# A change to a kernel

A Trainium2 kernel in raw Bass. Each change is traced through the code before it is run; then its result is given, and at the end why.

## The inputs

From the reference program:

~~~python
D_MODEL = 1024
BATCH = 1
SEQ = 512
DEPTH = 2
DEC_BATCH = 8
DEC_SEQ = 4
PAST_LEN = 1024
PAGE_SIZE = 128
N_ATTN_LAYERS = (DEPTH + 1) // 2
N_CONV_LAYERS = DEPTH // 2
A_WIDTH = D_MODEL // 2
HD_A = 64
H_A = A_WIDTH // (2 * HD_A)
DK_A = 2 * HD_A
DV_A = 2 * HD_A
B_WIDTH = D_MODEL - A_WIDTH
CONV_B_WIDTH = 31
C_WIDTH = D_MODEL
CONV_C_WIDTH = 3
IN_EVEN = 3 * A_WIDTH + 2 * B_WIDTH
N_GROUPS = 4
EXPERTS_PER_GROUP = 8
N_EXPERTS = N_GROUPS * EXPERTS_PER_GROUP
TOP_K_IN_GROUP = 2
F_EXPERT = 512
MOE_BLOCK = 128
Q_BLOCK = 128
ALIBI_MAX = 8.0
EPS = 1e-6
NEG_BIG = -1e30
kernel_name = 'hybrid_diffattn_conformer_shortconv_hmoe_step'
~~~

The reference program's inputs, by name, type and shape:

~~~text
x_prompt: float32 [1, 512, 1024]
x_sample: float32 [8, 4, 1024]
cache_k: float32 [1, 80, 128, 4, 128]
cache_v: float32 [1, 80, 128, 4, 128]
state_conv_b: float32 [1, 8, 30, 512]
state_conv_c: float32 [1, 8, 2, 1024]
page_table: int32 [8, 8]
c_prompt: float32 [1, 1024]
c_sample: float32 [8, 1024]
norm_mix_g: float32 [2, 1024]
norm_ffn_g: float32 [2, 1024]
w_ada: float32 [2, 1024, 6144]
b_ada: float32 [2, 6144]
w_in_a: float32 [1, 1024, 2560]
q_norm_g: float32 [1, 2, 64]
k_norm_g: float32 [1, 2, 64]
lam_q1: float32 [1, 64]
lam_k1: float32 [1, 64]
lam_q2: float32 [1, 64]
lam_k2: float32 [1, 64]
subln_g: float32 [1, 128]
convb_w: float32 [1, 31, 1, 512]
convb_b: float32 [1, 512]
convb_ln_g: float32 [1, 512]
convb_ln_b: float32 [1, 512]
w_out_a: float32 [1, 1024, 1024]
w_in_c: float32 [1, 1024, 3072]
convc_w: float32 [1, 3, 1, 1024]
w_out_c: float32 [1, 1024, 1024]
w_group: float32 [2, 1024, 4]
b_group: float32 [2, 4]
w_router: float32 [2, 1024, 32]
b_router: float32 [2, 32]
w_gate_up: float32 [2, 32, 1024, 1024]
w_down: float32 [2, 32, 512, 1024]
~~~

## The kernel

This version passes the check below. Parts that the changes do not touch are left out, as marked.

~~~python
from contextlib import ExitStack
import numpy as np
import concourse.bass as bass
from concourse import mybir
F32 = mybir.dt.float32
I32 = mybir.dt.int32
ALU = mybir.AluOpType
ACT = mybir.ActivationFunctionType
AX = mybir.AxisListType.X
P = 128
D = 1024
KD = D // P
TP, NSEQ, TS = 512, 8, 4
NS = NSEQ * TS
T = TP + NS
NT = TP // P + 1
LS = NT - 1
# ... lines 18 to 22 left out
E, G, EG = 32, 4, 8
# ... lines 24 to 34 left out
NR = E + G
MODS = 6
SLOT = 4096
NSLOT = 6
# ... lines 39 to 77 left out
    to = np.arange(64)
# ... lines 79 to 95 left out
W_G, W_YB, W_SC, W_GS = 0, 1024, 2048, 8192
W_RA, W_RB = 9760, 8448
assert W_RA + KD * NS <= W_N and W_RB + KD * NS <= W_G2 and R_EX + 6 * 48 <= W_BP and W_G2 + D <= W_RA
def hybrid_step(nc, a, o):
    with ExitStack() as ctx:
# ... lines 101 to 104 left out
        ring = sb("ring", [P, NSLOT, SLOT])
        X = sb("X", [P, NT, D])
        Hb = sb("Hb", [P, NT, D])
        hT = sb("hT", [P, KD, T])
        W = sb("W", [P, W_N])
        C = sb("C", [P, NC])
        modT = sb("modT", [P, 2 * MODS * KD, 9])
        scT = sb("scT", [P, 4, KD, 9])
        wr = sb("wr", [P, 2, KD, NR])
        rb = sb("rb", [P, 2, NR])
# ... lines 115 to 121 left out
        idx = sb("idx", [P, 2, NT], I32)
        wts = sb("wts", [P, 2, NT])
        late = sb("late", [P, 1])
        ps = ctx.enter_context(nc.psum_tensor("ps", [P, 8, 512], F32))
        x_dram = nc.dram_tensor("x_rows", (XR, D), F32).ap()
        ident, ones, upper = C[:, C_ID:C_ID + P], C[:, C_ONE:C_ONE + P], C[:, C_UP:C_UP + P]
# ... lines 128 to 140 left out
        def bank(b, *dims, rows=P, at=0):
            v = ps[0:rows, b, at:at + int(np.prod(dims))]
            if len(dims) == 1:
                return v
            n = "abcd"[:len(dims)]
            return v.rearrange(f"p ({' '.join(n)}) -> p {' '.join(n)}", **dict(zip(n, dims)))
        uT, uS = w(W_U, 4, PAD + TP), w(W_US, 4, NSEQ, PAD + TS)
        cv, V, raw, sg = w(W_CV, 4, T), w(W_V, NT, 512), w(W_RAW, 3, 512), w(W_SG, T)
        hflat = Hb[:, :, :].rearrange("p a b -> p (a b)")
        QT = hflat[:, 0:H * T].rearrange("p (h t) -> p h t", h=H)
        KT = hflat[:, H * T:2 * H * T].rearrange("p (h t) -> p h t", h=H)
        sq = hflat[:, 2 * H * T:2 * H * T + 512]
        zT = hflat[:, 0:KD * T].rearrange("p (c t) -> p c t", c=KD)
        vS, vK, vN = w(W_VS, KD, NSEQ, 2 + TS), w(W_VK, KD, 2), w(W_VN, KD, NS)
        xg, xT = w(W_XG, 2, D), w(W_XT, 2, KD, P)
        hh, hhT, yh = w(W_HH, 2, 256), w(W_HT, 2, 2, P), w(W_Y, 2, 512)
        xg2, xT2 = w(W_XG2, D, rows=XC), w(W_XT2, KD, XC)
# ... lines 158 to 163 stand in the diff
            if i < 2:
                return hflat[0:r, D * at:D * at + D]
            if i < LS:
                return W[0:r, D * (at - 4):D * (at - 4) + D]
            return tflat[0:r, D * (1 + k):D * (2 + k)]
        def store_rows(eng, at, y, done_sem, parts=2):
            r, n = P // parts, D // parts
            for z in range(parts):
                eng.dma_start(x_dram[at, n * z:n * z + n], y[r * z:r * z + r, :]).then_inc(done_sem, 16)
        SMP_U, SMP_QKV, SMP_WO, SMP_IN = 0, 2, (5, 13), 7
        smp_rows = (W[0:P, W_RB:W_RB + 512], W[0:P, W_RB + 512:W_RB + 1024], sq)
        smp_rows_wo = (W[0:P, W_GS + D:W_GS + D + 512], W[0:P, 3072:3584])
        smp_done = [W[0:P, at:at + 4 * 3 * NS].rearrange("p (q s t) -> p q s t", q=4, s=3) for at in (W_RB + 1024, W_RB)]
        def rows(i):
            return P if i < LS else NS
        def toks(i):
            return slice(P * i, P * i + rows(i))
        def mod(l, m):
            return modT[:, MODS * KD * l + KD * m:MODS * KD * l + KD * m + KD, :]
        slot_in = [sem(f"slot_in{s}") for s in range(NSLOT)]
        v_in = [sem(f"v_in{j}") for j in range(2)]
        phase_end = sem("phase_end")
        S = {n: sem(n) for n in (
            "params_in x_in page_in c_tr c_ev smp_mm smp_ok ada_mm row_ok row_tr prm_tr lam_sum lam_exp ada_ev "
# ... lines 188 to 192 left out
            "bch_mm cg_ok z_ok vs_in vs_tr vs_ok vo_tr vo_ok dve carried rows_set pad_set c_in misc_in route_in").split()}
        per_layer = dict(rms1_sum=NT, rms1_root=1, rms1_inv=1, rms2_sum=NT, rms2_root=NT, xn_a=2, xn_d=3, tr1=KD + 1,
                         ev1a=4, ev1d=5, gate_mm=1, gate_ev=4, wo_mm=2 * NT, wo_mul=2 * NT, wo_add=2 * NT, bc_mm=1,
                         bc_ev=8, rep_ok=4, h_ok=NT, disp=32 * NT, tr2=2 * LS + 1, ev2a=2 * LS + 1, lg_mm=1,
                         r_dif=1, r_exp=1, r_ok=1, cnt_mm=1, idx_ok=1, bounds=1, gate2_mm=1,
                         gate2_ev=4, y_w1=NT, y_add=NT)
        L = {n: sem(n) for n in per_layer}
        def layer_wait(eng, l, name, n):
            eng.wait_ge(L[name], per_layer[name] * l + n)
        M = {n: sem("m_" + n) for n in "xt_mm xa_ok xd_ok g0_mm gu_mm silu_ok h_ok ht_mm ht_ok down_mm y_ok".split()}
# ... lines 203 to 263 left out
        def _(sp):
            def load(s, src):
                sp.dma_start(ring[:, s, :].rearrange("p (k n) -> p k n", k=KD), src).then_inc(slot_in[s], 16)
# ... lines 267 to 273 left out
            for s, col in enumerate((3, 4, 0, 1, 2)):
                if s >= 2:
                    sp.wait_ge(S["ada_mm"], s - 1)
                load(s, wina[:, :, 512 * col:512 * col + 512])
            sp.wait_ge(S["ada_mm"], ADA0)
            ada_load(ADA0)
            wouta = a["w_out_a"][0].rearrange("(k p) n -> p k n", p=P)
            for l in range(2):
                for dst, src in ((rb[:, l, 0:G], a["b_group"][l:l + 1, :].to_broadcast([P, G])),
                                 (rb[:, l, G:NR], a["b_router"][l:l + 1, :].to_broadcast([P, E])),
                                 (wr[:, l, :, 0:G], a["w_group"][l].rearrange("(k p) n -> p k n", p=P)),
                                 (wr[:, l, :, G:NR], a["w_router"][l].rearrange("(k p) n -> p k n", p=P))):
                    sp.dma_start(dst, src).then_inc(S["route_in"], 16)
            sp.wait_ge(S["page_in"], 16)
            ck = a["cache_k"][0].rearrange("n r h d -> n r (h d)")
            cvd = a["cache_v"][0].rearrange("n r h d -> n r (h d)")
            def cache(s, n, src):
                for g in range(NPG):
                    page = sp.value_load(pgt[0:1, n * NPG + g:n * NPG + g + 1], min_val=0, max_val=a["cache_k"].shape[1] - 1)
                    sp.dma_start(ring[:, s, 512 * g:512 * g + 512], src[page, :, :]).then_inc(slot_in[s], 16)
            sp.wait_ge(S["u_mm"], 4)
            cache(0, 0, ck)
            cache(1, 1, ck)
            for n in range(ADA0 + 1, ADA):
                if n < ADA0 + 4:
                    sp.wait_ge(S["tok_mm"], NT * (n - ADA0))
                else:
                    sp.wait_ge(S["ada_mm"], n - 3)
                ada_load(n)
            sp.wait_ge(S["ada_mm"], ADA - 3)
            load(5, wouta[:, :, 0:512])
            sp.wait_ge(S["ada_mm"], ADA)
            load(4, wouta[:, :, 512:1024])
            for n in range(2, NSEQ):
                sp.wait_ge(S["sp_kt"], 8 * (n - 1))
                cache(n % 2, n, ck)
            for n in (6, 7):
                sp.wait_ge(S["sp_kt"], 8 * (n + 1))
                cache(n % 2, n, cvd)
            def experts(l):
                gu = a["w_gate_up"][l].rearrange("e (p k) n -> e p k n", p=P)
                dn = a["w_down"][l].rearrange("e (k p) n -> e p k n", p=P)
                def part(e, j, k):
                    src = gu[e, :, 4 * k:4 * k + 4, :] if k < 2 else dn[e, :, :, :]
# ... lines 318 to 323 stand in the diff
                        layer_wait(sp, 0, "wo_mm", NT if s == 5 else 2 * NT)
                    elif s < 2:
                        layer_wait(sp, 1, "wo_mm", NT * (s + 1))
                    else:
                        sp.wait_ge(S["bch_mm"], 4 * (s // 3 + 1))
                    part(EG * (s // 3), s // 3, s % 3)
                def rows_in(p, j):
                    sp.wait_ge(M["xt_mm"], pdone(l, p - 2))
                    sp.dma_start(xg[:, j, :], x_dram[bass.ds(P * p, P), :]).then_inc(x_in[j], 16)
                def step(n, j, e, pair=None):
                    sp.wait_ge(M["g0_mm"], done(l, n))
                    part(e, j, 0)
                    sp.wait_ge(M["gu_mm"], done(l, n))
                    part(e, j, 1)
                    if pair is not None:
                        rows_in(*pair)
                    sp.wait_ge(M["down_mm"], done(l, n))
# ... lines 341 to 346 stand in the diff
                    step(4 * q + 1, 1, 3 * EG + q)
                    step(4 * q + 2, 0, q + 1, pair=(2 * q + 3, 1))
                    step(4 * q + 3, 1, EG + q + 1)
                    step(4 * q + 4, 0, 2 * EG + q + 1, pair=None if last else (2 * q + 4, 0))
                with sp.Fori(0, 6) as q:
# ... lines 352 to 354 left out
            def slots_done(l, n):
                for k, name in enumerate(("g0_mm", "gu_mm", "down_mm")):
                    sp.wait_ge(M[name], done(l, n))
# ... lines 358 to 360 left out
            for j in range(2):
                if j:
                    for i in range(NT):
                        sp.wait_ge(y_in[i], 32)
                for k in slots_done(0, E - 2 + j):
                    col = D * k + 512 * j
                    load(3 * j + k, winc[:, :, col:col + 512])
            woutc = a["w_out_c"][0].rearrange("(k p) n -> p k n", p=P)
            sp.wait_ge(S["bch_mm"], 4)
# ... lines 370 to 373 left out
        def _(pe):
            mm, tr = nc.tensor.matmul, nc.tensor.transpose
            def tile8(s):
                return ring[:, s, :].rearrange("p (k n) -> p k n", k=KD)
# ... lines 378 to 382 left out
            for c in range(KD):
                x = tr(ps[:, 7, 9 * c:9 * c + 9], W[0:9, W_C + P * c:W_C + P * c + P], ident[0:9, 0:9])
# ... lines 385 to 387 left out
            def ada_product(n, b):
                pe.wait_ge(slot_in[ada_slot(n)], ada_in(n))
# ... lines 390 to 399 left out
            for n in range(ADA0):
# ... lines 401 to 403 left out
                if n == 0:
# ... lines 405 to 407 left out
                    tr(ps[:, 6, 165:289], W[0:124, 2 * P:3 * P], ident[0:124, 0:124]).then_inc(S["prm_tr"], 1)
                    continue
# ... lines 410 to 415 left out
            def sample_strips(b, src, s):
                for k in range(KD):
                    z = 32 * (k % 4)
                    x = mm(ps[z:z + 32, b, :], src[:, k, TP:T], tile8(s)[:, k, :], start=(k < 4), stop=(k >= 4),
                           skip_group_check=True)
                x.then_inc(S["smp_mm"], 1)
            def strip_turn(to, rowbuf, m):
                return mm(to, rowbuf[:, P * m:P * m + P], C[:, C_SUM:C_SUM + NS], start=True, stop=True)
            def strip_sum(n, to, rowbuf):
                pe.wait_ge(S["smp_ok"], n + 1)
                return mm(to, C[:, C_SUM:C_SUM + NS], rowbuf, start=True, stop=True)
            def norm_transposes(l):
                layer_wait(pe, l, "xn_a", 2)
                layer_wait(pe, l, "xn_d", 3)
                for c in range(KD):
                    if c >= 4:
                        layer_wait(pe, l, "ev1a" if c % 2 == 0 else "ev1d", (c - 4) // 2 + 1)
                    for i in range(4):
                        x = tr(ps[:, c % 4, P * i:P * i + P], Hb[:, i, P * c:P * c + P], ident)
                    x.then_inc(L["tr1"], 1)
                for c in range(KD):
                    x = tr(ps[:, 4, NS * c:NS * c + NS], Hb[0:NS, LS, P * c:P * c + P], ident[0:NS, 0:NS])
# ... lines 438 to 440 left out
            def spread(l, n, src, b0, at=W_RA):
                for c in range(KD):
                    mm(ps[:, b0 + c // 4, P * (c % 4):P * (c % 4) + P], src[:, c, 0:1].to_broadcast([P, P]), ident,
                       start=True, stop=True)
                layer_wait(pe, l, "rep_ok", n)
                for c in range(KD):
                    x = mm(ps[0:NS, b0 + 2 + c // 4, P * (c % 4):P * (c % 4) + P], w(at, KD, NS)[:, c, :], ident,
                           start=True, stop=True)
                return x
            def h_spreads(l):
# ... lines 451 to 472 stand in the diff
            for m in range(4):
                if m >= 2:
                    pe.wait_ge(S["u_ok"], 2 * (m - 1))
                for s in range(2):
                    if m == 0:
                        sample_strips(6 + s, hT, s)
                    ws = tile8(s)[:, :, P * m:P * m + P]
                    for k in range(KD):
                        x = mm(ps[:, 2 * (m % 2) + s, :], ws[:, k, :], hT[:, k, 0:TP], start=(k == 0), stop=(k == KD - 1))
                if m == 0:
                    pe.wait_ge(S["smp_ok"], SMP_U + 2)
# ... lines 484 to 488 left out
            for r in range(2):
                for c in range(4):
                    x = tr(ps[:, 6 + r, 120 * c:120 * c + 120], w(W_RAW + 512 * r, 4, P, rows=120)[:, c, :],
                           ident[0:120, 0:120])
# ... lines 493 to 495 left out
            for u in range(3 * NT):
                s, i = 2 + u // NT, u % NT
                if i == 0:
                    pe.wait_ge(slot_in[s], 32)
                if i == LS - 1:
                    sample_strips(5, hT, s)
                if u >= 4:
                    pe.wait_ge(S["tok_copy"], u - 3)
                if i == LS:
                    x = strip_sum(SMP_QKV + u // NT, ps[0:NS, u % 4, :], sg[:, 0:512] if u < 2 * NT else raw[:, 2, :])
                else:
                    for k in range(KD):
                        x = mm(ps[:, u % 4, :], hT[:, k, toks(i)], tile8(s)[:, k, :], start=(k == 0), stop=(k == KD - 1))
# ... lines 509 to 552 left out
            def norm_sums(h):
                pe.wait_ge(S["on_sq"], h + 1)
                mm(ps[:, 6, :], ones, sq, start=True, stop=True).then_inc(S["on_mm"], 1)
# ... lines 556 to 587 left out
            def key_turns(n, q):
                c = 8 * n + q
                if q == 0:
                    pe.wait_ge(slot_in[n % 2], seq * (n // 2) + seq + 16)
# ... lines 592 to 627 left out
            def weights(g):
# ... lines 629 to 635 left out
                mm(ps[0:NS, 2, 64:128], w(W_S, PAST + NS)[:, PAST:PAST + NS], cm, start=True, stop=True).then_inc(
                    S["sp_pt"], 1)
            def values(i):
# ... lines 639 to 642 left out
                else:
                    pe.wait_ge(slot_in[n % 2], 5 * seq + 16)
# ... lines 645 to 655 left out
            def gather(i):
# ... lines 657 to 662 left out
                for h in range(H):
                    x = mm(ps[:, 3, TS * h:TS * h + TS],
# ... lines 665 to 698 left out
            mm(ps[:, 4, 0:H * NS], ones, sq[:, 0:H * NS], start=True, stop=True).then_inc(S["on_mm"], 1)
            pe.wait_ge(S["on_root"], H + 1)
            h_spreads(0)
            layer_wait(pe, 0, "bc_ev", 4)
            spread(0, 3, mod(0, 2), 0).then_inc(L["gate_mm"], 1)
            meet(pe, 5)
            layer_wait(pe, 0, "gate_ev", 4)
# ... lines 706 to 736 stand in the diff
                    L["cnt_mm"], 1)
                spread(l, 4, mod(l, 5), 0).then_inc(L["gate2_mm"], 1)
                meet(pe, k0)
                def gate_up(xt, j, half, signal):
                    for k in range(4 * half, 4 * half + 4):
                        at = ring[:, 3 * j + half, D * (k % 4):D * (k % 4) + D].rearrange("p (g f) -> p g f", g=2)
                        for z in range(2):
                            x = mm(ps[CAP * z:CAP * z + CAP, 2 + j, :], xt[:, k, :], at[:, :, 256 * z:256 * z + 256],
                                   start=(k == 0), stop=(k == KD - 1))
                    x.then_inc(signal, 1)
                def h_turns(src, j, signal):
                    for k in range(2):
                        x = tr(ps[:, 4 + 3 * j, P * k:P * k + P], src[:, P * k:P * k + P], ident)
                    x.then_inc(signal, 1)
                def down(ht, j, signal):
                    for k in range(FE // P):
                        for z in range(2):
                            at = D * k + 512 * z
                            x = mm(ps[CAP * z:CAP * z + CAP, 5 + j, :], ht[:, k % 2, CAP * (k // 2):CAP * (k // 2) + CAP],
                                   ring[:, 3 * j + 2, at:at + 512], start=(k == 0), stop=(k == FE // P - 1))
                    x.then_inc(signal, 1)
                def pair_turns(lane, count, p):
# ... lines 759 to 762 left out
                    for k in range(KD):
                        x = tr(ps[:, k // 4, P * (k % 4):P * (k % 4) + P], xg[:, lane, k:D:KD], ident)
                    x.then_inc(M["xt_mm"], 1)
                def landed(j, k, p):
                    pe.wait_ge(slot_in[3 * j + k], p * 16 + (base_in[l][3 * j + k] + 16))
                def step(n, j, p, lane, nxt=None):
                    def one_pass(c):
# ... lines 770 to 772 left out
                        for k in range(KD):
                            x = tr(ps[:, 0, XC * k:XC * k + XC], xg2[:, k:D:KD], ident[0:XC, 0:XC])
                        x.then_inc(F["products"], 1)
                        pe.wait_ge(F["dve"], c * 4 - 3)
                        pe.wait_ge(M["h_ok"], done(l, n - 2))
# ... lines 778 to 788 left out
                        tr(ps[:, 4 + 3 * j, 0:P], hh2, ident).then_inc(F["products"], 1)
# ... lines 790 to 801 left out
                    pe.wait_ge(M["h_ok"], done(l, n - 2))
# ... lines 803 to 811 left out
                    pe.wait_ge(M["h_ok"], done(l, n))
# ... lines 813 to 847 left out
            for c in range(KD):
                if c >= 2:
                    pe.wait_ge(S["z_ok"], c - 1)
                for s in range(3):
                    r = 3 * (c // 4) + s
                    if c % 4 == 0:
                        pe.wait_ge(slot_in[r], in0[r] + 16 * PAIRS + 16)
                        if s:
                            pe.wait_ge(S["smp_ok"], SMP_IN + r)
# ... lines 857 to 860 left out
                if c % 4 == 0:
                    pe.wait_ge(S["smp_ok"], SMP_IN + 3 * (c // 4) + 3)
# ... lines 863 to 878 left out
        def _(act):
            fn = nc.scalar.activation
            def copy(out, src, **k):
                return fn(out, src, ACT.Copy, **k)
# ... lines 883 to 893 left out
            act.dma_start(X[0:NS, LS, :], a["x_sample"].rearrange("s t d -> (s t) d")).then_inc(S["x_in"], 16)
# ... lines 895 to 904 left out
            fn(W[0:9, W_C:W_C + D], W[0:9, W_C:W_C + D], ACT.Silu).then_inc(S["c_ev"], 1)
            act.wait_ge(S["c_tr"], 1)
            copy(cT[:, :, 0:9], bank(7, KD, 9)).then_inc(S["c_ev"], 1)
# ... lines 908 to 913 left out
            def ada_row(n, b, at):
                act.wait_ge(S["ada_mm"], n + 1)
                copy(w(at, 512), ps[:, b, :]).then_inc(S["row_ok"], 1)
# ... lines 917 to 922 left out
            def rms(l, r):
# ... lines 924 to 927 left out
                root(st[:, 8:8 + NT], st[:, 0:NT], D).then_inc(L[f"rms{r}_root"], 1)
            def h_rows(l):
                layer_wait(act, l, "bc_mm", 1)
                for n, at in enumerate((W_AP, W_AS, W_BP, W_BS)):
                    r = NS if n % 2 else P
                    for z in range(2):
                        copy(w(at + 512 * z, 512, rows=r), ps[0:r, 2 * n + z, :]).then_inc(L["bc_ev"], 1)
            def norm(l):
# ... lines 936 to 941 left out
                for i in range(2):
                    fn(Hb[:, i, :], X[:, i, :], ACT.Copy, scale=st[:, 16 + i:17 + i]).then_inc(L["xn_a"], 1)
# ... lines 944 to 948 left out
            def sample_row(n, b, to):
                act.wait_ge(S["smp_mm"], n + 1)
                copy(to, ps[:, b, :]).then_inc(S["smp_ok"], 1)
            def gates(l, name, to=w(W_G, D), to_s=w(W_GS, D, rows=NS), b=4):
                layer_wait(act, l, name + "_mm", 1)
                for z in range(2):
                    copy(to[:, 512 * z:512 * z + 512], ps[:, b + z, :]).then_inc(L[name + "_ev"], 1)
                    copy(to_s[:, 512 * z:512 * z + 512], ps[0:NS, b + 2 + z, :]).then_inc(L[name + "_ev"], 1)
# ... lines 957 to 963 left out
            act.dma_start(x_dram.rearrange("(n p) d -> p n d", p=P), X[:, 0:1, :].to_broadcast([P, XR // P, D])).then_inc(
# ... lines 965 to 968 left out
            for m in range(4):
# ... lines 970 to 973 left out
                fn(sg[:, TP:T], ps[:, 4, 64 * m + NS:64 * m + 2 * NS], ACT.Sigmoid).then_inc(S["u_sig"], 1)
# ... lines 975 to 979 left out
            for u in range(3 * NT):
# ... lines 981 to 990 left out
                if u >= 2 * NT:
                    copy(V[0:r, i, :], ps[0:r, u % 4, :]).then_inc(S["tok_copy"], 1)
# ... lines 993 to 999 left out
                copy(raw[0:r, u % 3, :], ps[0:r, u % 4, :]).then_inc(S["tok_copy"], 1)
# ... lines 1001 to 1012 left out
            copy(so[0:PAD, 0:512], ps[0:PAD, 6, :]).then_inc(S["uo_ev"], 1)
            copy(so[0:NS, 512:1024], ps[0:NS, 4, :]).then_inc(S["uo_ev"], 1)
            ada_row(4, 7, W_AR)
            for c in range(4):
# ... lines 1017 to 1019 left out
                fn(w(W_RAW, 2, T)[:, c % 2, :], cv[:, c, :], ACT.Square).then_inc(S["ln_sq"], 1)
            act.wait_ge(S["ln_mm"], 5)
            root(sg[:, 0:TP], ps[:, 2, :], 512).then_inc(S["ln_root"], 1)
            root(sg[:, TP:T], ps[:, 3, 0:NS], 512).then_inc(S["ln_root"], 1)
# ... lines 1024 to 1049 left out
            for u in range(4 * H):
# ... lines 1051 to 1057 left out
                copy(w(W_PT, 4, TP)[:, 0:i + 1, P * i:P * i + P], bank(4 + u % 2, i + 1, P)).then_inc(S["at_pt"], 1)
                if i == 3:
# ... lines 1060 to 1062 left out
                    copy(hT[:, h, 0:TP], ps[:, 6, :]).then_inc(S["at_ov"], 1)
                    act.wait_ge(S["at_ov"], h + 1)
                    fn(sq, hT[:, h, 0:TP], ACT.Square).then_inc(S["on_sq"], 1)
# ... lines 1066 to 1072 left out
            def keys(n, qs):
                for q in qs:
# ... lines 1075 to 1077 left out
                    copy(w(W_KT, 2 * H, 512)[:, q, :], ps[:, 4, :]).then_inc(S["sp_eva"], 1)
# ... lines 1079 to 1081 left out
            def weights(g):
# ... lines 1083 to 1085 left out
                copy(w(W_PS, 64 * NPG), ps[:, 3, :]).then_inc(S["sp_ptev"], 1)
                copy(w(W_PS + 64 * NPG, 64, rows=NS), ps[0:NS, 2, 64:128]).then_inc(S["sp_ptev"], 1)
            def values(i):
# ... lines 1089 to 1091 left out
                copy(w(W_OS, 2, 512)[:, i % 2, :], ps[:, 6 + i % 2, :]).then_inc(S["sp_oev"], 1)
# ... lines 1093 to 1106 left out
            meet(act, 4)
            fn(sq[:, 0:H * NS].rearrange("p (h t) -> p h t", h=H), hT[:, 0:H, TP:T], ACT.Square).then_inc(S["on_sq"], 1)
            act.wait_ge(S["on_mm"], H + 1)
            root(w(W_RN, H * NS), ps[:, 4, 0:H * NS], 2 * HD).then_inc(S["on_root"], 1)
            h_rows(0)
# ... lines 1112 to 1131 stand in the diff
                gates(l, "gate2", w(W_G2, D), tflat[0:NS, 0:D], 0)
                meet(act, k0)
                def flat(x):
                    return x.rearrange("p a b -> p (a b)")
                def pair_turned(lane, count, p):
# ... lines 1137 to 1139 left out
                    copy(flat(xT[:, lane, 0:4, :]), ps[:, 0, :]).then_inc(M["xa_ok"], 1)
                def step(n, j, p, lane, nxt=None):
# ... lines 1142 to 1159 left out
                    copy(yh[:, j, :], ps[:, 5 + j, :]).then_inc(M["y_ok"], 1)
# ... lines 1161 to 1170 left out
            def norm_tile(j):
                i, r = in_turn[j], rows(in_turn[j])
                layer_wait(act, 0, "y_add", j + 1)
                fn(Hb[0:r, i, :], X[0:r, i, :], ACT.Square, accum_out=st[0:r, i:i + 1]).then_inc(L["rms1_sum"], 1)
                layer_wait(act, 1, "rms1_sum", j + 1)
                root(st[0:r, 8 + i:9 + i], st[0:r, i:i + 1], D).then_inc(L["rms1_root"], 1)
# ... lines 1177 to 1185 left out
            act.dma_start(w(W_ST, D, rows=16), a["state_conv_c"][0].rearrange("s t c -> (s t) c")).then_inc(S["vs_in"], 16)
# ... lines 1187 to 1190 left out
            for c in range(KD):
# ... lines 1192 to 1198 left out
                copy(g[:, 0:TP], ps[:, 4 * (c % 2) + 1, :]).then_inc(S["cg_ok"], 1)
                if c % 4 == 0:
                    copy(smp_done[c // 4], bank(7 if c < 4 else 3, 4, 3, NS)).then_inc(S["cg_ok"], 1)
            meet(act, 7)
            act.wait_ge(S["vo_tr"], 1)
            for z in range(2):
                copy(tflat[0:2, 512 * z:512 * z + 512], ps[0:2, z, :]).then_inc(S["vo_ok"], 1)
                copy(tflat[0:NS, D + 512 * z:D + 512 * z + 512], ps[0:NS, 2 + z, :]).then_inc(S["vo_ok"], 1)
            act.wait_ge(S["vo_ok"], 4)
            act.dma_start(o["conv_c_prompt"][0, 0], tflat[0:2, 0:D]).then_inc(S["out_dma"], 16)
            for s in range(NSEQ):
                act.dma_start(o["conv_c_sample"][0, s], tflat[TS * s + 2:TS * s + 4, D:2 * D]).then_inc(S["out_dma"], 16)
# ... lines 1211 to 1221 left out
        def _(dve):
# ... lines 1223 to 1241 left out
            def ada_mod(n, b):
                dve.wait_ge(S["row_tr"], n + 1)
                tt(modT[:, 4 * n:4 * n + 4, :], bank(b, 4, 9), b3(bT[:, 4 * n:4 * n + 4], 9), ALU.add).then_inc(S["ada_ev"], 1)
# ... lines 1245 to 1301 left out
            for r in range(2):
                v.tensor_copy(uS[:, :, 4 * r:4 * r + 4, 0:PAD], bank(6 + r, 4, 4, PAD)).then_inc(S["st_ev"], 1)
# ... lines 1304 to 1353 left out
            def norm_scale(h):
# ... lines 1355 to 1357 left out
                stt(out=hT[:, h, 0:TP], in0=hT[:, h, 0:TP], scalar=subg, in1=r, op0=ALU.mult, op1=ALU.mult).then_inc(
# ... lines 1359 to 1421 left out
            def gather(i):
                n = order_v[i]
                dve.wait_ge(S["sp_ot"], i + 1)
                v.tensor_copy(hT[:, 0:H, TP + TS * n:TP + TS * n + TS], bank(3, H, TS)).then_inc(
# ... lines 1426 to 1438 left out
            for i in range(3, NSEQ):
                gather(i)
            meet(dve, 4)
            def repeat(src, at=W_RA):
                v.tensor_copy(w(at, KD, NSEQ, TS), b3(src[:, :, 1:9], TS)).then_inc(L["rep_ok"], 1)
# ... lines 1444 to 1454 stand in the diff
                tt(hv, hv, w(W_BP if i < LS else W_BS, D, rows=r), ALU.add).then_inc(L["h_ok"], 1)
            h_repeats(0)
            dve.wait_ge(S["on_root"], H + 1)
            rn = w(W_RN, H, NS)
            link(v.reciprocal(rn, rn))
            stt(out=hT[:, 0:H, TP:T], in0=hT[:, 0:H, TP:T], scalar=subg, in1=rn, op0=ALU.mult, op1=ALU.mult).then_inc(
                S["on_ok"], 1)
            layer_wait(dve, 0, "bc_mm", 1)
            repeat(mod(0, 2))
# ... lines 1464 to 1482 stand in the diff
                hot, mh = w(R_HOT, 2, NT, E), w(R_MH, 2, NT, E)
                cum = w(R_CUM, NT + 1, E)
                ex, pa, pb = (w(R_EX + 48 * n, 48) for n in range(3))
                bef, far = (w(R_EX + 144 + 32 * n, E) for n in range(2))
                i32, i32m, grpm = (C[:, x:x + E].unsqueeze(1).to_broadcast([P, NT, E]) for x in (C_I32, C_I32M, C_GRPM))
# ... lines 1488 to 1493 left out
                layer_wait(dve, l, "lg_mm", 1)
                dve.wait_ge(S["route_in"], 128)
                link(tt(lg[:, 0:LS, :], bank(5, LS, NR), rb[:, l:l + 1, :].to_broadcast([P, LS, NR]), ALU.add))
                link(tt(lg[0:NS, LS, :], ps[0:NS, 5, NR * LS:NR * NT], rb[0:NS, l, :], ALU.add))
# ... lines 1498 to 1506 left out
                link(tt(me, lg[:, :, G:NR], t1, ALU.add))
                for q, (src, top) in enumerate(((me, v1), (m2, v2))):
# ... lines 1509 to 1540 left out
                v.tensor_copy(idx[:, :, :].rearrange("p k i -> p (k i)"), st[:, 24:24 + 2 * NT]).then_inc(L["idx_ok"], 1)
# ... lines 1542 to 1558 left out
                def step(n, j, p, lane, nxt=None):
# ... lines 1560 to 1574 left out
                    tt(hh[:, j, :], hh[:, j, :], ps[:, 2 + j, 256:512], ALU.mult).then_inc(M["h_ok"], 1)
# ... lines 1576 to 1590 left out
            def norm_tile(j):
# ... lines 1592 to 1594 left out
                ts(Hb[0:r, i, :], X[0:r, i, :], st[0:r, 16 + i:17 + i], None, ALU.mult).then_inc(L["xn_d"], 1)
# ... lines 1596 to 1614 left out
            v.tensor_copy(vS[:, :, :, 0:2], bank(7, KD, NSEQ, 2)).then_inc(S["vs_ok"], 1)
            dve.wait_ge(S["vs_ok"], 1)
            y3s = y3[:, TP:T].rearrange("p (s t) -> p s t", t=TS)
            for c in range(KD):
# ... lines 1619 to 1634 left out
                tt(zT[:, c, TP:T], y3[:, TP:T], smp_done[c // 4][:, c % 4, 0, :], ALU.mult).then_inc(S["z_ok"], 1)
# ... lines 1636 to 1642 left out
        def _(pool):
            g = nc.gpsimd
            meet(pool, 0)
            for u in range(2 * NT):
# ... lines 1647 to 1652 left out
                if u >= NT:
# ... lines 1654 to 1656 left out
                    dst = (o["k_prompt"][0, 0, toks(i)].rearrange("t h d -> t (h d)") if i < LS
                           else o["k_sample"][0].rearrange("s t h d -> (s t) (h d)"))
                    pool.dma_start(dst, raw[0:r, u % 3, :]).then_inc(S["kv_out"], 16)
            for i in range(NT):
                pool.wait_ge(S["tok_copy"], 2 * NT + i + 1)
                dst = (o["v_prompt"][0, 0, toks(i)].rearrange("t h d -> t (h d)") if i < LS
# ... lines 1663 to 1667 left out
            def cache(n):
                for k in range(NPG):
                    page = pool.value_load(pgt[0:1, n * NPG + k:n * NPG + k + 1], min_val=0,
                                           max_val=a["cache_v"].shape[1] - 1)
                    pool.dma_start(ring[:, 2 + n % 2, 512 * k:512 * k + 512], cvp[page, :, :]).then_inc(v_in[n % 2], 16)
# ... lines 1673 to 1675 left out
            cache(0)
            cache(1)
            for n in range(2, 6):
                pool.wait_ge(S["sp_ov"], n - 1)
                cache(n)
# ... lines 1681 to 1688 stand in the diff
                        L["wo_add"], 1)
            pool.wait_ge(S["rows_set"], 16)
            out_add(0)
            def ffn(l, k0):
                layer_wait(pool, l, "h_ok", NT)
                layer_wait(pool, l, "idx_ok", 1)
# ... lines 1695 to 1701 stand in the diff
                meet(pool, k0)
                def step(n, j, p, lane, nxt=None):
                    def one_pass(c):
                        pool.wait_ge(F["products"], c * 4 - 3)
                        carry(pool)
# ... lines 1707 to 1715 left out
                for i in in_turn:
                    for k in range(2):
                        g.indirect_dma_start(out=y_pair(i, k), out_offset=None, in_=x_dram,
                                             in_offset=bass.IndirectOffsetOnAxis(ap=idx[0:rows(i), k, i:i + 1], axis=0),
# ... lines 1720 to 1728 left out
_OUTS = [("y_prompt", (1, TP, D)), ("y_sample", (NSEQ, TS, D)), ("k_prompt", (1, 1, TP, H, P)),
         ("v_prompt", (1, 1, TP, H, P)), ("k_sample", (1, NSEQ, TS, H, P)), ("v_sample", (1, NSEQ, TS, H, P)),
         ("conv_b_prompt", (1, 1, PAD, 512)), ("conv_b_sample", (1, NSEQ, PAD, 512)),
         ("conv_c_prompt", (1, 1, 2, D)), ("conv_c_sample", (1, NSEQ, 2, D))]
# ... lines 1733 to 1738 left out
    given.update(consts=constants(), prompt_bias=prompt_bias(), sample_bias=sample_bias(), slot_numbers=slot_numbers())
# ... lines 1740 to 1747 left out
~~~

## The check

Each version is built for the chip and then run in the instruction-level simulator with its race detector on. The run must end, and the outputs must be finite and agree with the reference within bounds. A version can fail by a data race, a semaphore race, a deadlock, NaN or inf, wrong values, a read of memory that it has not written, or a refusal by the build. The simulator fills memory that was never written with NaN and refuses most reads of bytes that still belong to an earlier tile. The race detector takes semaphore waits and drains, with what follows from them, as order. Queue order serves between TensorE's matmuls and transposes, except in the row-tile case below; on another engine it does not order a compute instruction's write after an earlier compute instruction's read, whatever the distance. It also counts as data races, when nothing orders them, two engines on one PSUM bank and 32-partition quadrant, reads included; two matmuls from different row tiles of one tiling mode into one bank and quadrant; and two Pool instructions in which different Q7 cores both read or both write the same 16 partitions, the cores being counted from each operand's start partition. A wait on an engine's compute instruction covers its earlier compute instructions. Most reads of SBUF or PSUM bytes last written under another tensor's name are refused, padding included.

## Change 1, to the kernel above

~~~diff
--- before.py
+++ after.py
@@ -158,6 +158,14 @@
         hh2, hhT2, yh2 = w(W_HH2, P), w(W_HT2, 4, XC), w(W_Y2, 256)
         tflat = hT[:, :, :].rearrange("p c t -> p (c t)")
         in_turn = (LS,) + tuple(range(LS))
+        out_units = ((0, 0), (1, 0), (0, 1), (1, 1), (0, 2), (1, 2), (0, 3), (0, LS), (1, LS), (1, 3))
+        norm_turn = (0, 1, 2, LS, 3)
+        def whole(i):
+            return out_units.index((1, i)) + 1
+        def h_row(l, i):
+            if l and i < LS:
+                return ring[:, 4, D * i:D * i + D]
+            return Hb[0:P if i < LS else NS, i, :]
         def y_pair(i, k):
             at = 2 * i + k
             r = P if i < LS else NS
@@ -318,6 +326,8 @@
                     sp.dma_start(ring[:, 3 * j + k, :].rearrange("p (k n) -> p k n", k=4), src).then_inc(
                         slot_in[3 * j + k], 16)
                 for s in range(NSLOT):
+                    if l and s == 4:
+                        continue
                     if l == 0 and s < 4:
                         sp.wait_ge(S["sp_ov"], (6, 7, 5, 8)[s])
                     elif l == 0:
@@ -341,6 +351,8 @@
                     part(e, j, 2)
                 layer_wait(sp, l, "disp", 32 * NT)
                 rows_in(0, 0)
+                if l:
+                    part(EG, 1, 1)
                 rows_in(1, 1)
                 step(0, 0, 2 * EG, pair=(2, 0))
                 def quad(q, last=False):
@@ -451,22 +463,70 @@
                 spread(l, 1, scT[:, 2 + l, :, :], 0)
                 spread(l, 2, mod(l, 3), 4, W_RB).then_inc(L["bc_mm"], 1)
             def out_proj(l, yT, slots, arrived):
-                for n, s in enumerate(slots):
-                    pe.wait_ge(slot_in[s], arrived[n])
-                    for i in range(NT):
-                        u = n * NT + i
-                        if i == LS - 1:
-                            layer_wait(pe, l, "gate_ev", 4)
-                            sample_strips(4 + n, yT, s)
-                        if u >= 4:
-                            layer_wait(pe, l, "wo_mul", u - 3)
-                        if i == LS:
-                            strip_sum(SMP_WO[l] + n, ps[0:NS, u % 4, :], smp_rows_wo[n]).then_inc(L["wo_mm"], 1)
-                            continue
+                def unit(u):
+                    n, i = out_units[u]
+                    if u < 2:
+                        pe.wait_ge(slot_in[slots[n]], arrived[n])
+                    if u >= 4:
+                        layer_wait(pe, l, "wo_mul", u - 3)
+                    if i == LS:
+                        x = strip_sum(SMP_WO[l] + n, ps[0:NS, u % 4, :], smp_rows_wo[n])
+                    else:
                         for k in range(KD):
-                            x = mm(ps[0:rows(i), u % 4, :], yT[:, k, toks(i)], tile8(s)[:, k, :],
+                            x = mm(ps[:, u % 4, :], yT[:, k, toks(i)], tile8(slots[n])[:, k, :],
                                    start=(k == 0), stop=(k == KD - 1))
-                        x.then_inc(L["wo_mm"], 1)
+                    x.then_inc(L["wo_mm"], 1)
+                def strips(n):
+                    layer_wait(pe, l, "gate_ev", 4)
+                    if n:
+                        pe.wait_ge(S["smp_ok"], SMP_WO[l] + n)
+                    sample_strips(4, yT, slots[n])
+                def h_turns(j):
+                    i = norm_turn[j]
+                    layer_wait(pe, l, "h_ok", j + 1)
+                    if i == LS:
+                        for c in range(KD):
+                            x = tr(ps[:, 4, NS * c:NS * c + NS], h_row(l, LS)[:, P * c:P * c + P], ident[0:NS, 0:NS])
+                        x.then_inc(L["tr2"], 1)
+                        return
+                    layer_wait(pe, l, "gate_ev", 4)
+                    if j:
+                        layer_wait(pe, l, "ev2a", 2 * min(j, 3) + (j > 3))
+                    for c in range(KD):
+                        x = tr(ps[:, 6 + c // 4, P * (c % 4):P * (c % 4) + P], h_row(l, i)[:, P * c:P * c + P], ident)
+                        if c % 4 == 3:
+                            x.then_inc(L["tr2"], 1)
+                def logits(j):
+                    i = norm_turn[j]
+                    layer_wait(pe, l, "ev2a", (2, 4, 6, 7, 9)[j])
+                    for k in range(KD):
+                        x = mm(ps[0:rows(i), 5, NR * i:NR * i + NR], hT[:, k, toks(i)], wr[:, l, k, :],
+                               start=(k == 0), stop=(k == KD - 1))
+                    if j == NT - 1:
+                        x.then_inc(L["lg_mm"], 1)
+                for u in range(3):
+                    unit(u)
+                h_turns(0)
+                unit(3)
+                strips(0)
+                if l == 0:
+                    pe.wait_ge(S["route_in"], 128)
+                logits(0)
+                unit(4)
+                h_turns(1)
+                unit(5)
+                strips(1)
+                logits(1)
+                unit(6)
+                h_turns(2)
+                unit(7)
+                unit(8)
+                unit(9)
+                logits(2)
+                h_turns(3)
+                logits(3)
+                h_turns(4)
+                logits(4)
             norm_transposes(0)
             pe.wait_ge(slot_in[0], 16)
             pe.wait_ge(slot_in[1], 16)
@@ -706,31 +766,6 @@
             out_proj(0, hT, (5, 4), (in0[5], in0[4]))
             def ffn(l, k0):
                 layer_wait(pe, l, "wo_mul", 2 * NT)
-                def logits(i):
-                    layer_wait(pe, l, "ev2a", min(2 * i + 2, 2 * LS + 1))
-                    for k in range(KD):
-                        x = mm(ps[0:rows(i), 5, NR * i:NR * i + NR], hT[:, k, toks(i)], wr[:, l, k, :],
-                               start=(k == 0), stop=(k == KD - 1))
-                    if i == LS:
-                        x.then_inc(L["lg_mm"], 1)
-                if l == 0:
-                    pe.wait_ge(S["route_in"], 128)
-                for i in range(LS):
-                    layer_wait(pe, l, "h_ok", i + 1)
-                    if i >= 2:
-                        layer_wait(pe, l, "ev2a", 2 * i - 2)
-                    for c in range(KD):
-                        x = tr(ps[:, 2 * (i % 2) + c // 4, P * (c % 4):P * (c % 4) + P], Hb[:, i, P * c:P * c + P], ident)
-                        if c % 4 == 3:
-                            x.then_inc(L["tr2"], 1)
-                    if i >= 1:
-                        logits(i - 1)
-                layer_wait(pe, l, "h_ok", NT)
-                for c in range(KD):
-                    x = tr(ps[:, 4, NS * c:NS * c + NS], Hb[0:NS, LS, P * c:P * c + P], ident[0:NS, 0:NS])
-                x.then_inc(L["tr2"], 1)
-                logits(LS - 1)
-                logits(LS)
                 layer_wait(pe, l, "r_ok", 1)
                 mm(ps[:, 6, 0:E * NT + E], ones, w(R_CUM, E * NT + E), start=True, stop=False, skip_group_check=True)
                 mm(ps[:, 6, 0:E * NT], upper, w(R_CC, E * NT), start=False, stop=True, skip_group_check=True).then_inc(
@@ -1112,20 +1147,33 @@
             gates(0, "gate", b=0)
             meet(act, 5)
             def ffn(l, k0):
-                for n in range(2):
-                    sample_row(SMP_WO[l] + n, 4 + n, smp_rows_wo[n])
-                for i in range(NT):
-                    r = rows(i)
-                    layer_wait(act, l, "wo_add", NT + i + 1)
+                def x_root(j):
+                    i, r = norm_turn[j], rows(norm_turn[j])
+                    layer_wait(act, l, "wo_add", whole(i))
                     fn(w(W_SC, D, rows=r), X[0:r, i, :], ACT.Square, accum_out=st[0:r, i:i + 1]).then_inc(L["rms2_sum"], 1)
-                    layer_wait(act, l, "rms2_sum", i + 1)
+                    layer_wait(act, l, "rms2_sum", j + 1)
                     root(st[0:r, 8 + i:9 + i], st[0:r, i:i + 1], D).then_inc(L["rms2_root"], 1)
-                for i in range(LS):
+                def h_turned(j):
+                    i = norm_turn[j]
+                    if i == LS:
+                        layer_wait(act, l, "tr2", 7)
+                        copy(hT[:, :, TP:T], bank(4, KD, NS)).then_inc(L["ev2a"], 1)
+                        return
                     for z in range(2):
-                        layer_wait(act, l, "tr2", 2 * i + z + 1)
-                        copy(hT[:, 4 * z:4 * z + 4, toks(i)], bank(2 * (i % 2) + z, 4, P)).then_inc(L["ev2a"], 1)
-                layer_wait(act, l, "tr2", 2 * LS + 1)
-                copy(hT[:, :, TP:T], bank(4, KD, NS)).then_inc(L["ev2a"], 1)
+                        layer_wait(act, l, "tr2", 2 * min(j, 3) + (j > 3) + z + 1)
+                        copy(hT[:, 4 * z:4 * z + 4, toks(i)], bank(6 + z, 4, P)).then_inc(L["ev2a"], 1)
+                x_root(0)
+                h_turned(0)
+                sample_row(SMP_WO[l], 4, smp_rows_wo[0])
+                x_root(1)
+                h_turned(1)
+                sample_row(SMP_WO[l] + 1, 4, smp_rows_wo[1])
+                x_root(2)
+                h_turned(2)
+                x_root(3)
+                x_root(4)
+                h_turned(3)
+                h_turned(4)
                 layer_wait(act, l, "r_dif", 1)
                 fn(st[:, 56:76], st[:, 56:76], ACT.Exp)
                 fn(st[:, 76:81], st[:, 76:81], ACT.Exp).then_inc(L["r_exp"], 1)
@@ -1444,11 +1492,11 @@
             def h_repeats(l):
                 repeat(scT[:, 2 + l, :, :])
                 repeat(mod(l, 3), W_RB)
-            def h_tile(l, i):
-                r = rows(i)
-                layer_wait(dve, l, "rms2_root", i + 1)
+            def h_tile(l, j):
+                i, r = norm_turn[j], rows(norm_turn[j])
+                layer_wait(dve, l, "rms2_root", j + 1)
                 link(v.reciprocal(st[0:r, 16 + i:17 + i], st[0:r, 8 + i:9 + i]))
-                hv = Hb[0:r, i, :]
+                hv = h_row(l, i)
                 x = stt(out=hv, in0=X[0:r, i, :], scalar=st[0:r, 16 + i:17 + i], in1=w(W_AP if i < LS else W_AS, D, rows=r),
                         op0=ALU.mult, op1=ALU.mult)
                 link(x)
@@ -1464,19 +1512,19 @@
             meet(dve, 5)
             def out_mul(l):
                 layer_wait(dve, l, "gate_ev", 4)
-                for u in range(2 * NT):
-                    z, i = divmod(u, NT)
+                for u, (z, i) in enumerate(out_units):
                     layer_wait(dve, l, "wo_mm", u + 1)
                     if u >= 2:
                         layer_wait(dve, l, "wo_add", u - 1)
                     tt(w(W_YB, 2, 512, rows=rows(i))[:, u % 2, :], ps[0:rows(i), u % 4, :],
                        w((W_G if i < LS else W_GS) + 512 * z, 512, rows=rows(i)), ALU.mult).then_inc(L["wo_mul"], 1)
-                    if l == 0 and u > NT:
-                        h_tile(l, u - NT - 1)
+                    if z and i < LS - 1:
+                        h_tile(l, i)
+                    if u == (9 if l else 8):
+                        h_tile(l, 3)
+                h_tile(l, 4)
             out_mul(0)
             def ffn(l, k0):
-                for i in range(LS if l == 0 else 0, NT):
-                    h_tile(l, i)
                 repeat(mod(l, 5))
                 lg = w(R_LG, NT, NR)
                 me, cc, t1, m2, pr = (w(x, NT, E) for x in (R_ME, R_CC, R_T, R_M2, R_PR))
@@ -1681,8 +1729,7 @@
             meet(pool, 4)
             meet(pool, 5)
             def out_add(l):
-                for u in range(2 * NT):
-                    z, i = divmod(u, NT)
+                for u, (z, i) in enumerate(out_units):
                     layer_wait(pool, l, "wo_mul", u + 1)
                     xv = X[0:rows(i), i, 512 * z:512 * z + 512]
                     g.tensor_tensor(xv, xv, w(W_YB, 2, 512, rows=rows(i))[:, u % 2, :], ALU.add).then_inc(
@@ -1695,7 +1742,7 @@
                 for i in range(NT):
                     for k in range(2):
                         g.indirect_dma_start(out=x_dram, out_offset=bass.IndirectOffsetOnAxis(
-                            ap=idx[0:rows(i), k, i:i + 1], axis=0), in_=Hb[0:rows(i), i, :], in_offset=None,
+                            ap=idx[0:rows(i), k, i:i + 1], axis=0), in_=h_row(l, i), in_offset=None,
                             bounds_check=XR - 1, oob_is_err=False).then_inc(L["disp"], 16)
                 layer_wait(pool, l, "disp", 32 * NT)
                 layer_wait(pool, l, "bounds", 1)
~~~

### Trace

1. The diff, hunk by hunk.
 - Helpers: `out_units`, `norm_turn`, `whole`, and `h_row`, which for layer 1 puts tiles 0 to 3 in ring slot 4 and leaves LS in `Hb`.
 - SP `experts`: in layer 1 slot 4 is skipped in the prefill and loaded after `disp`.
 - PE `out_proj`: units interleaved with turns (banks 6, 7 and 4), strips (bank 4 only) and logits (bank 5). The old block leaves PE `ffn`.
 - ACT `ffn`: `x_root`, `h_turned` and `sample_row` interleaved; `rms2_sum`, `rms2_root`, `ev2a`.
 - DVE: `h_tile` takes a turn number, and `out_mul` calls it inside its loop.
 - Pool: `out_add` follows `out_units`; the dispatch reads `h_row`.

2. Unit numbering, with LS = 4: u0 (0,0), u1 (1,0), u2 (0,1), u3 (1,1), u4 (0,2), u5 (1,2), u6 (0,3), u7 (0,LS), u8 (1,LS), u9 (1,3). So `whole` gives 2, 4, 6, 10 for tiles 0 to 3 and 9 for LS. All ten pairs occur once, so the per-layer totals of `wo_mm`, `wo_mul` and `wo_add` stay at 10. Since `x_root` waits `wo_add` at `whole(i)` and Pool adds in unit order, each tile is complete when it is squared.

3. Does the interleaving deadlock? First trip: PE issues u0 to u2, then `h_turns(0)` waits `h_ok` 1. DVE reaches `h_tile(l, 0)` after its u1, ACT `x_root(0)` needs `wo_add` 2, and Pool needs `wo_mul` 2, which DVE has already given. Next, ACT `h_turned(0)` needs `tr2` 2, which follows, and `sample_row` needs strips(0), issued after u3 with no wait on ACT's later work. Middle trip: `h_turns(1)` waits `h_ok` 2, from DVE after u3, from `x_root(1)` after the first `sample_row`; available. `strips(1)` waits `smp_ok` at `SMP_WO[l] + 1`, met by that same `sample_row`. Last trip: `h_turns(3)` (LS) takes `tr2` to 7 and `logits(3)` waits `ev2a` 7. Then `h_turns(4)` waits 2*3+1 = 7, `tr2` goes to 8 and 9, `h_turned(4)` waits 8 and 9, and `logits(4)` waits `ev2a` 9. In layer 0 DVE calls `h_tile(l, 3)` after u8, needing `wo_add` 9, already on its way; in layer 1 after u9. No cycle.

4. Do the PSUM banks meet? Units use `u % 4`, and from u4 each waits `wo_mul` u-3, so DVE has read the bank. In layer 0 the gate spread used banks 0 to 3, and `layer_wait(pe, 0, "gate_ev", 4)` stands before `out_proj(0, ...)`. In layer 1 the default is banks 4 to 7, and both `strips` and `h_turns(0)` wait `gate_ev` 4. Bank 4 passes from strips(0) to strips(1) through `smp_ok`, and to the LS turns after `strip_sum` waited for the second row. Banks 6 and 7 are reused after `ev2a` 2, 4 and 7. Bank 5 now holds only logits, in columns NR*i, each a closed group before the next, so a cleared written-bit costs nothing by the Trainium skill's PSUM page. DVE reads it after `lg_mm`.

5. Layer 0: `yT` is `hT`, and `h_turned` writes `hT`. Tile 0 is read by u0 and u1, before the turn; tile 1 by u2 and u3; tile 2 by u4 and u5, before `h_turns(2)`; the sample columns by both strips; tile 3 by u6 and u9, before `h_turns(4)`. The Trainium skill's tensor engine page says matmuls complete in program order, so the `tr2` waited by ACT covers those reads.

6. Layer 1: `yT` lies in `hflat`, that is `Hb`; `zT` is 8*544 = 4352 columns, and `Hb[..., LS, :]` starts at 4096. It therefore overlaps channel 7, tokens 288 and up. `h_tile` of LS comes after DVE waited `wo_mm` 10 (`u == (9 if l else 8)`), so every unit and strip has finished. Closed. Ring slot 4, 4*1024 = 4096 floats, fits the four other tiles exactly; its earlier `winc` reads precede the first `wo_mm` on PE. The late `part(EG, 1, 1)` stands after SP's wait on `disp` 32*NT, so the scatters have read it, and slot 4's `slot_in` count is the same as before.

7. The removed order of halves: who relied on slot n=0 being finished at `wo_mm` 5? SP did: `layer_wait(sp, 0, "wo_mm", NT if s == 5 else 2 * NT)` and `layer_wait(sp, 1, "wo_mm", NT * (s + 1))`. Neither line is changed. Layer 0: slots are (5, 4), and slot 5 is still read by u6 when the count is 5. But SP's loop takes s = 4 first, with the wait for 10, so by s = 5 all ten are done. Closed by the loop order.

8. Layer 1, same question: s = 0 comes first and waits 2*NT + NT = 15, that is u0 to u4 of this layer, then issues `part(0, 0, 0)` into `ring[:, 0, :]`. The call of `out_proj` for layer 1 is left out, but the s < 2 waits at NT and 2*NT point to w_out_c in slots 0 and 1, slot 0 first: with the old half-by-half order slot 1 first would not be safe. In the new order u6 is (0,3), which reads `tile8(slots[0])`, slot 0, for k = 0 to 7. When the count reaches 15, PE still has `h_turns(1)`, u5, strips(1) and logits(1) before u6.

9. Does anything hold SP until u6? Between the wait and the DMA there is only `part`, whose printed lines compute the source and start the transfer with `slot_in[0]` as signal. SP's earlier waits are on `bch_mm` and the end of layer 0; the lines around its call of `experts(1)` are left out, but SP itself loads w_out_c and the printed NT wait would be idle if a later one stood before it. On the other side, u6 waits only `wo_mul` 3 and data-side semaphores, and `slot_in[slots[0]]` was waited at u0 for the old load. Neither the DMA write nor the matmul read waits for the other. s = 1 waits 20 and is safe.

10. Weighing. The dependency cycle, the banks, `hT` in layer 0, `Hb` LS in layer 1 and slot 4 all close. The remaining fault is the write of expert weights into slot 0 while u6 of layer 1 still has to read w_out_c there. It is unordered on every schedule, and the PE's stop at `h_ok` 2 makes a real overwrite likely, which would also spoil values; the race is the first thing to be reported. Forecast: a data race on ring slot 0.

Verdict before the run: it fails with a data race (chance of passing: 5 in 100).

### Result

The version failed with a data race.

~~~text
RaceCondition: Single-core race (core 0)
READ(ring) without proper synchronization with prior op WRITE(ring) that updates slot_in0 to 960, but this READ only waited on slot_in0 >= 944. The prior op is SDMA packets on HWDGE queue of SP (qSPDynamicHW) engines 0,1,2,3,4,5,6,7,8,9,10,11,12,13,14,15 (#239 on engine 0).
Prior Instruction I-1445 :  SP DMACopy wait:S[wo_mm]>=15 out=[dt.float32@ring_set:[[24576, 128], [1, 4096]]] in=[dt.float32@in_w_gate_up_dram_set+33554432:[[8192, 128], [1, 4096]]] queue=qSPDynamicHW mode=Copy oob_is_err=True cce_op=AluOpType.bypass single_packet=False ant_dge_precooked=True  update:S[slot_in0]+=16
Current Instruction I-5826 :  PE Matmult wait:S[wo_mul]>=13 out=[dt.float32@ps_set+1024:[[4096, 128], [1, 512]]] in=[dt.float32@ring_set:[[24576, 128], [1, 512]], dt.float32@Hb_set+384:[[5120, 128], [1, 128]]] start_tensor_calc=True stop_tensor_calc=False tile_size=(128, 128) tile_position=(0, 0) 
~~~

## Trying a fix

Step 8 found this fault. The message's SP copy, waiting `wo_mm` 15, is its s = 0 load; the matmul, waiting `wo_mul` 13 = 10 + 6 - 3, is its u6, and 960 against 944 is `slot_in0`. SP must wait for each slot's last unit.

~~~diff
--- before.py
+++ after.py
@@ -332,7 +332,7 @@
                         sp.wait_ge(S["sp_ov"], (6, 7, 5, 8)[s])
                     elif l == 0:
-                        layer_wait(sp, 0, "wo_mm", NT if s == 5 else 2 * NT)
+                        layer_wait(sp, 0, "wo_mm", 2 * NT)
                     elif s < 2:
-                        layer_wait(sp, 1, "wo_mm", NT * (s + 1))
+                        layer_wait(sp, 1, "wo_mm", out_units.index((s, LS - 1)) + 1)
                     else:
                         sp.wait_ge(S["bch_mm"], 4 * (s // 3 + 1))
~~~

The layer 1 waits become 10 + 7 = 17, after u6, and 10 + 10 = 20, after u9; both strips come earlier, so every read of slots 0 and 1 is covered. The layer 0 line no longer leans on loop order. No `slot_in` count moves, and `out_proj` needs none of these expert loads, so no cycle appears. What remains is a second race hidden behind the first, in left-out lines or around slot 4. Chance of passing: 87 in 100.

The patched version passed the check.

The pass confirms the cause; the patched version was not run on a chip. The layer 1 edit cures the fault: 17 and 20 are the counts of the last units on slots 0 and 1. The count for slot 1 was 20 before as well; the refill of slot 0 now waits for u6, the last reader of that slot, instead of u4. The layer 0 edit adds no order, since s = 4 already waited for all ten units; no run tested it alone.

## Why change 1 failed

The rule comes from the code and the message: a ring slot may be refilled only after its last reader, so this wait, or another that SP has passed before it, must cover that reader. Before the change the half-by-half loop of `out_proj` protected these lines, for a full half meant a finished slot. A chip could be harmed: the Trainium skill's overview calls unsynchronised access to one memory a real hazard, and expert weights could replace w_out_c under the matmul (not run).

The trace in hindsight. The forecast was right and by the real cause. Steps 7 to 9 decided it. Step 8 inferred slot 0 for w_out_c from the printed waits, as the layer 1 call of `out_proj` is left out; the message's read at ring offset 0 settles that. Step 9 left SP's lines around `experts(1)` open; the race report settles it, since an earlier wait of SP that covered u6 would have counted as order. Step 10's remark that a real overwrite is likely was not tested: the run stopped at the race, before any values were compared.

To carry over. When a change reorders the units counted by a semaphore, recount every unchanged wait on it in other queues: here SP must, by this wait or an earlier one, still have waited for the last reader of a ring slot before it refills that slot.
